# A change to a kernel

A Trainium2 kernel in raw Bass. Each change is traced through the code before it is run; then its result is given, and at the end why.

## The inputs

From the reference program:

~~~python
D_MODEL = 1024
BATCH = 1
SEQ = 1024
DEPTH = 1
N_META = 16
D_MIX = D_MODEL
RWKV_W = D_MIX // 2
RWKV_HEAD = 64
RWKV_HEADS = RWKV_W // RWKV_HEAD
DECAY_RANK = 64
AAA_RANK = 64
GATE_RANK = 160
LRU_W = D_MIX - RWKV_W
LRU_BLOCKS = 8
LRU_BLOCK = LRU_W // LRU_BLOCKS
CONV_WIDTH = 4
LRU_C = 8.0
N_GROUPS = 4
EXPERTS_PER_GROUP = 8
N_EXPERTS = N_GROUPS * EXPERTS_PER_GROUP
TOP_K = 2
D_EXPERT = 512
MOE_BLOCK = 128
LN_EPS = 1e-5
GN_EPS = 64e-5
DEEPNORM_ALPHA = (2 * DEPTH) ** 0.25
DEEPNORM_BETA = (8 * DEPTH) ** -0.25
OFF_R = 0
OFF_K = OFF_R + RWKV_W
OFF_V = OFF_K + RWKV_W
OFF_W = OFF_V + RWKV_W
OFF_A = OFF_W + DECAY_RANK
OFF_G = OFF_A + AAA_RANK
RWKV_COLS = OFF_G + GATE_RANK
OFF_LX = RWKV_COLS
OFF_LG = OFF_LX + LRU_W
N_IN = OFF_LG + LRU_W
kernel_name = "hymba_rwkv7_rglru_hmoe_deepnorm"
F32 = jnp.float32
~~~

## The kernel

This version passes the check below. Parts that the changes do not touch are left out, as marked.

~~~python
from contextlib import ExitStack
import concourse.bass as bass
from concourse import mybir
F32 = mybir.dt.float32
BF16 = mybir.dt.bfloat16
F16 = mybir.dt.float16
I32 = mybir.dt.int32
U32 = mybir.dt.uint32
ALU = mybir.AluOpType
ACT = mybir.ActivationFunctionType
AXX = mybir.AxisListType.X
D = 1024
SEQ = 1024
META = 16
P = 128
KD = D // P
NT = SEQ // P
HEAD = 64
PAIRS = 4
CH = 64
NCH = 17
TP = NCH * CH
# ... lines 23 to 28 left out
N_RWKV = 1824
# ... lines 30 to 42 left out
        self.sem, self.names = sem, list(names)
    def at(self, turn, name):
        return turn * len(self.names) + (self.names.index(name) + 1)
def build(nc, a, out, scratch):
    ctx = ExitStack()
    with ctx:
# ... lines 49 to 53 left out
        class Region:
            def __init__(self, at):
                self.at = at
            def take(self, *shape):
# ... lines 58 to 65 left out
                elif len(shape) == 3:
                    v = v.rearrange("p (a b c) -> p a b c", b=shape[1], c=shape[2])
                return v
        R = Region(0)
        ident = R.take(P)
        blk = R.take(2, HEAD)
        ident2 = R.take(HEAD)
        m_strict = R.take(2, HEAD)
        m_incl = R.take(HEAD)
        m_sub = R.take(5, 2 * HEAD).rearrange("p l (h c) -> p l h c", c=HEAD)
        m_supT = R.take(2, HEAD)
# ... lines 77 to 80 left out
        mu = R.take(15)
        prm = R.take(12, 4)
        ln0c = R.take(2, KD)
        (P_W0, P_A0, P_KK, P_KA, P_RK, P_GG, P_GB, P_CB, P_BR, P_BI, P_LAM, P_K1) = range(12)
        cw = R.take(4, 4)
# ... lines 86 to 92 left out
        wc = R.take(PAIRS, NCH)
        wlr = R.take(512)
        BASE = R.at
        AR = R.take(PAIRS, 2, TP)
        BT = R.take(PAIRS, TP)
        KT = R.take(PAIRS, TP)
        VT = R.take(PAIRS, TP)
        BON = R.take(PAIRS, TQ)
# ... lines 101 to 122 left out
        wrg = VT[:, 0, 0:512].rearrange("p (j c) -> p j c", c=P)
        wig = VT[:, 0, 512:1024].rearrange("p (j c) -> p j c", c=P)
        LA = VT[:, 1, 0:TQ]
        YL = VT[:, 2, 0:SEQ]
        YZ = KT[:, 0, 0:D]
        XL = VT[:, 3, 0:1044]
# ... lines 129 to 131 left out
        s_const = sem("s_const")
        s_prm = sem("s_prm")
        s_gate_w = sem("s_gate_w")
        s_const_done = sem("s_const_done")
        s_lnp = sem("s_lnp")
        s_xin = [sem(f"s_xin{i}") for i in range(2)]
        s_ln = Steps(sem("s_ln"), ["st0", "st1", "agg", "rstd", "xhat"])
        s_std = sem("s_std")
        s_hf = sem("s_hf")
        s_tp = sem("s_tp")
        s_ht, s_hl = sem("s_ht"), sem("s_hl")
        s_whi, s_wlo = sem("s_whi"), sem("s_wlo")
        s_hst = [sem(f"s_hst{i}") for i in range(2)]
        s_yz, s_yzd = sem("s_yz"), sem("s_yzd")
        s_zcol = sem("s_zcol")
        s_setup = sem("s_setup")
        s_hp, s_absl, s_expl, s_c8 = sem("s_hp"), sem("s_absl"), sem("s_expl"), sem("s_c8")
        def cols(kind, j):
            base = {"r": 0, "k": 512, "v": 1024, "lx": N_RWKV, "gl": N_RWKV + 512}
            if kind == "z":
                return (1536 + P * j, P if j < 2 else 32)
            return base[kind] + P * j, P
# ... lines 154 to 163 stand in the diff
        s_job = sem("s_job")
        SHIFTED = [j for j in JOBS if j[0] in ("z", "r", "k", "v")]
        def bank(job, rows=P):
            s = J[job] % 2
            return ps[0:rows, 3 * s:3 * s + 3, 0:SEG]
        def seg3(v):
            return v.rearrange("p (s c) -> p s c", c=SEG)
        s_gelu = sem("s_gelu")
        s_uev = sem("s_uev")
        s_udif = sem("s_udif")
        s_ush = sem("s_ush")
        s_zact = sem("s_zact")
        s_zg = sem("s_zg")
        LRU_D = Steps(sem("s_lrud"), ["c0", "c1", "c2", "c3", "gr", "m2", "gi", "ga", "gb", "scan", "y"])
        s_lx = sem("s_lx")
        LRU_A = Steps(sem("s_lrua"), ["gr", "gi", "la", "gs", "ln", "rc", "sq"])
        s_yst = sem("s_yst")
        PR_D = Steps(sem("s_prd"), ["sg", "cs", "csx", "a", "kk", "ssm", "kkn", "kc", "k2", "q", "bon",
                                    "b0", "b", "k", "r", "at"])
        PR_A = Steps(sem("s_pra"), ["sg", "a", "sq", "iw", "ln", "rt", "w63", "wx", "w"])
        s_z0 = sem("s_z0")
        RC = Region(AFTER)
        slot = []
        for s in range(2):
            d = {n: RC.take(PAIRS, 2, HEAD) for n in
                 ("Ab", "Bb", "Kb", "Vb",
                  "Mb", "Nb",
                  "Db", "Tb", "Pb",
                  "Vtb", "Xb", "Zb",
# ... lines 193 to 196 left out
            slot.append(d)
        SB = [RC.take(PAIRS, 2, HEAD) for _ in range(2)]
# ... lines 199 to 206 left out
        CB = [Steps(sem(f"s_cb{s}"), ["SB"]) for s in range(2)]
# ... lines 208 to 216 left out
        GN_D = Steps(sem("s_gnd"), ["n", "aff", "bon", "g"])
# ... lines 218 to 221 left out
        RF = Region(BASE + PAIRS * 2 * TP)
# ... lines 223 to 323 left out
        def first(n):
            return isinstance(n, int) and n == 0
        def shifted(kind, j):
            if kind == "r":
                return AR[:, j, 1, PAD:TP]
            if kind == "k":
                return KT[:, j, PAD:TP]
            if kind == "v":
                return VT[:, j, PAD:TP]
            return (Z0[:, 1:TQ], TM[0][:, 1:TQ], TM[1][0:32, 1:TQ])[j]
        def finish(pl, g, ti):
            b = ti % 2
            pl.wait_ge(O_D.sem, O_D.at(ti, "xhat"))
            g.tensor_tensor(o_x[b], o_x[b], lng, ALU.mult).then_inc(O_P.sem, 1)
            pl.wait_ge(O_P.sem, O_P.at(ti, "gain"))
            g.tensor_tensor(o_x[b], o_x[b], lnb, ALU.add).then_inc(O_P.sem, 1)
        @block.sync
        def _(sp):
            for ti in range(NT + 1):
                b = ti % 2
                if ti >= 2:
                    sp.wait_ge(s_ln.sem, s_ln.at(ti - 2, "xhat"))
                src = meta_d if ti == 0 else x_d[0, (ti - 1) * P:ti * P, :]
                sp.dma_start(xb[b][0:rows(ti), :], src).then_inc(s_xin[b], 16)
                if ti == 1:
                    for n, j in enumerate(WTILES[0:2]):
# ... lines 350 to 355 stand in the diff
                sp.dma_start(wraw[n % 2][:, :, 0:w],
                             a["w_in"][0, :, c0:c0 + w].rearrange("(k p) c -> p k c", p=P)).then_inc(s_w[n % 2], 16)
            sp.wait_ge(s_wlo, len(WTILES))
            sp.dma_start(lng, a["ln1_g"].to_broadcast([P, D])).then_inc(s_ln1, 16)
            sp.dma_start(lnb, a["ln1_b"].to_broadcast([P, D])).then_inc(s_ln1, 16)
            for s in range(2):
                last = (NCH - 1 - s) // 2
                sp.wait_ge(CE[s].sem, CE[s].at(last, "YS"))
                sp.wait_ge(CA[s].sem, CA[s].at(last, "Y"))
            sp.wait_ge(CD[0].sem, CD[0].at((NCH - 1) // 2, "Q"))
            sp.wait_ge(CB[1].sem, CB[1].at((NCH - 1) // 2 - 1, "SB"))
            sp.wait_ge(s_yst, 16 * 4)
            sp.dma_start(wgu[:, 0, :], a["w_g_up"][0, 0:P, :]).then_inc(s_wgu, 16)
            sp.dma_start(wgu[0:32, 1, :], a["w_g_up"][0, P:GATE, :]).then_inc(s_wgu, 16)
            sp.dma_start(yl, ylru_dram.rearrange("(j p) t -> p j t", p=P)).then_inc(s_yl, 16)
            sp.dma_start(wo, a["w_out"][0].rearrange("(k p) n -> p k n", p=P)).then_inc(s_wo, 16)
            sp.wait_ge(GN_D.sem, GN_D.at(2 * PAIRS - 1, "g"))
            sp.dma_start(wr[:, :, 0:NG], a["w_router_grp"][0].rearrange("(k p) n -> p k n", p=P)).then_inc(s_wr, 16)
            sp.dma_start(wr[:, :, NG:NG + NE], a["w_router_exp"][0].rearrange("(k p) n -> p k n", p=P)).then_inc(s_wr, 16)
            sp.dma_start(br[:, 0:NG], a["b_router_grp"].to_broadcast([P, NG])).then_inc(s_wr, 16)
            sp.dma_start(br[:, NG:NG + NE], a["b_router_exp"].to_broadcast([P, NE])).then_inc(s_wr, 16)
            for row, name in ((ln0g, "ln0_g"), (ln0b, "ln0_b")):
# ... lines 378 to 385 left out
            def weights(n, e):
                srcs = (("w_exp_gate", KD), ("w_exp_up", KD), ("w_exp_down", KF))
                for k, (name, kk) in enumerate(srcs):
                    if first(n):
# ... lines 390 to 405 left out
                with sp.If(n_over > j):
                    sp.wait_ge(s_yo[j % 2], 16 * (NE // 2 + j // 2 + 1))
            for ti in range(NT):
                b = ti % 2
                if ti >= 2:
                    sp.wait_ge(O_D.sem, O_D.at(ti - 2, "xhat"))
                sp.dma_start(hr[b], h1_dram[ti * P:(ti + 1) * P, :]).then_inc(s_hr[b], 16)
                if ti >= 1:
                    sp.wait_ge(O_P.sem, O_P.at(ti - 1, "bias"))
                    sp.dma_start(out[0, (ti - 1) * P:ti * P, :], o_x[1 - b]).then_inc(s_out[1 - b], 16)
            sp.wait_ge(O_P.sem, O_P.at(NT - 1, "bias"))
            sp.dma_start(out[0, (NT - 1) * P:NT * P, :], o_x[(NT - 1) % 2]).then_inc(s_out[(NT - 1) % 2], 16)
            for b in range(2):
                sp.wait_ge(s_out[b], 16 * (NT // 2))
        @block.gpsimd
        def _(pl):
            g = nc.gpsimd
            count = [0]
            def const(ins):
                count[0] += 1
                ins.then_inc(s_const, 1)
                pl.wait_ge(s_const, count[0])
# ... lines 428 to 453 stand in the diff
                                      pattern=[[1, P]], channel_multiplier=-1))
                const(g.memset(XL[:, 0:3], 0.0))
                const(g.memset(reset, 1.0))
                const(g.memset(reset[:, CH - Q0:CH - Q0 + CH * (NCH - 2) + 1:CH], 0.0))
                for m in (blk, m_strict, m_supT, ident2, m_sub):
                    const(g.memset(m, 0.0))
                for h in range(2):
                    rws = slice(h * HEAD, (h + 1) * HEAD)
                    const(g.memset(blk[rws, h, :], 1.0))
                    const(g.affine_select(out=m_incl[rws, :], in_=ones[rws, 0:HEAD], compare_op=ALU.is_ge, fill=0.0,
                                          base=0, pattern=[[1, HEAD]], channel_multiplier=-1))
                    const(g.affine_select(out=m_strict[rws, h, :], in_=ones[rws, 0:HEAD], compare_op=ALU.is_gt, fill=0.0,
                                          base=0, pattern=[[1, HEAD]], channel_multiplier=-1))
                    const(g.affine_select(out=ident2[rws, :], in_=ident2[rws, :], compare_op=ALU.not_equal, fill=1.0,
                                          base=0, pattern=[[-1, HEAD]], channel_multiplier=1))
                    odd = m_supT[rws, h, :].rearrange("p (a b) -> p a b", b=2)[:, :, 1]
                    const(g.affine_select(out=odd, in_=odd, compare_op=ALU.not_equal, fill=1.0,
                                          base=0, pattern=[[-2, HEAD // 2]], channel_multiplier=1))
                for l in LV:
                    w = 2 << l
                    n = HEAD // (2 * w)
                    for h in range(2):
                        rws = slice(h * HEAD, (h + 1) * HEAD)
                        even = m_sub[rws, l, h, :].rearrange("p (a b c) -> p a b c", b=2, c=w)[:, :, 0, :]
                        const(g.memset(even, 1.0))
                        const(g.affine_select(out=even, in_=even, compare_op=ALU.is_ge, fill=0.0, base=-w,
                                              pattern=[[-2 * w, n], [0, w]], channel_multiplier=1))
                        const(g.affine_select(out=even, in_=even, compare_op=ALU.is_ge, fill=0.0, base=2 * w - 1,
                                              pattern=[[2 * w, n], [0, w]], channel_multiplier=-1))
                g.memset(lamt[:, 4, :], 1.0 / 19).then_inc(s_const_done, 1)
            def rest(ti):
                r = rows(ti)
                c0 = 1 if ti == 0 else XQ + (ti - 1) * P
                pl.wait_ge(s_ht, ti + 1)
                g.tensor_tensor(hT[1][:, :, c0:c0 + r], ht32[ti % 2][:, :, 0:r], hT[0][:, :, c0:c0 + r],
                                ALU.subtract).then_inc(s_hl, 1)
            for ti in range(NT + 1):
                if ti:
                    pl.wait_ge(s_ln.sem, s_ln.at(ti, "xhat"))
# ... lines 493 to 498 stand in the diff
                pl.dma_start(ylru_dram[j * P:(j + 1) * P, :], YL).then_inc(s_yst, 16)
            g.memset(YZ, 0.0).then_inc(s_yz, 1)
            pl.wait_ge(s_yz, 1)
            pl.dma_start(y_dram[NE * P:NBLK * P, :].rearrange("(b p) n -> p b n", p=P),
                         YZ.rearrange("p (o n) -> p o n", o=1).to_broadcast([P, OVER, D])).then_inc(s_yzd, 16)
            for j in range(3):
                lru_store(j)
            for n, (kind, j) in enumerate(SHIFTED):
                pl.wait_ge(s_uev, n + 1)
                r = cols(kind, j)[1]
                if (kind, j) == ("z", 2):
                    lru_store(3)
                if (kind, j) == ("r", 0):
                    pl.wait_ge(s_yst, 16 * 4)
                    pl.wait_ge(s_yzd, 16)
                    for arr in (AR[:, :, 0, 0:PAD], AR[:, :, 1, 0:PAD], BT[:, :, 0:PAD], KT[:, :, 0:PAD], VT[:, :, 0:PAD]):
                        g.memset(arr, 0.0).then_inc(s_z0, 1)
                dst = shifted(kind, j)
                g.tensor_tensor(dst, UB[0:r, n % 2, 0:TQ - 1], UB[0:r, n % 2, 1:TQ], ALU.subtract).then_inc(s_udif, 1)
            def blocks(dst, src):
                return g.tensor_tensor(dst, src.rearrange("p a (o c) -> p a o c", o=1).to_broadcast([P, PAIRS, 2, HEAD]),
                                       blk.rearrange("p (o h) c -> p o h c", o=1).to_broadcast([P, PAIRS, 2, HEAD]), ALU.mult)
            def prep(s, n, c):
                d = slot[s]
                if not first(n):
# ... lines 524 to 535 stand in the diff
            turn((0,), (NCH - 1) // 2, NCH - 1)
            pl.wait_ge(GN_D.sem, GN_D.at(2 * PAIRS - 1, "g"))
            g.iota(i4, pattern=[[1, NE]], base=0, channel_multiplier=0, allow_small_or_imprecise_dtypes=True).then_inc(s_rtc, 1)
            g.iota(th7, pattern=[[P, 7]], base=P, channel_multiplier=0, allow_small_or_imprecise_dtypes=True).then_inc(s_rtc, 1)
            g.iota(j16, pattern=[[1, OVER]], base=0, channel_multiplier=0, allow_small_or_imprecise_dtypes=True).then_inc(s_rtc, 1)
            g.iota(tokid, pattern=[[P, NT]], base=0, channel_multiplier=1).then_inc(s_rtc, 1)
            g.memset(ztab, 0.0).then_inc(s_rtc, 1)
            pl.wait_ge(s_rtc, 5)
            pl.dma_start(tok_dram.rearrange("(p b) o -> p (b o)", p=P), ztab.bitcast(I32)).then_inc(s_zt, 16)
            pl.wait_ge(s_ln1, 32)
            pl.wait_ge(s_ln0, 32)
            def residual(ti):
                b = ti % 2
                pl.wait_ge(s_hin[b], 16 * (ti // 2 + 1))
                g.tensor_tensor(hb[b], hb[b], ln0g, ALU.mult).then_inc(F_H.sem, 1)
                pl.wait_ge(F_H.sem, F_H.at(ti, "gain"))
                g.tensor_tensor(hb[b], hb[b], ln0b, ALU.add).then_inc(F_H.sem, 1)
            residual(0)
            for ti in range(NT):
                b = ti % 2
                if ti + 1 < NT:
                    residual(ti + 1)
                pl.wait_ge(F_D.sem, F_D.at(ti, "xhat"))
# ... lines 559 to 570 left out
            with nc.allow_non_contiguous_dma(reason="slot table to columns"):
# ... lines 572 to 616 left out
        def _(dv):
# ... lines 618 to 628 left out
            for ti in range(NT + 1):
                b, r = ti % 2, rows(ti)
                dv.wait_ge(s_xin[b], 16 * (ti // 2 + 1))
                for hf in range(2):
                    own(s_ln, ti, f"st{hf}", v.bn_stats(out=st6[0:r, hf, :], in_=xb[b][0:r, hf * 512:(hf + 1) * 512]))
                v.bn_aggr(out=mv[0:r, :], in_=st6[0:r, :, :].rearrange("p a b -> p (a b)")).then_inc(s_ln.sem, 1)
                dv.wait_ge(s_std, ti + 1)
                own(s_ln, ti, "rstd", v.reciprocal(rstd[0:r, 1:2], rstd[0:r, 0:1]))
                if ti >= 2:
                    dv.wait_ge(s_tp, 2 * (ti - 1))
                    if ti >= 3:
                        dv.wait_ge(s_hst[b], 16 * ((ti - 1) // 2))
                own(s_ln, ti, "xhat", v.tensor_scalar(xh[b][0:r, :], xb[b][0:r, :], mv[0:r, 0:1], rstd[0:r, 1:2],
                                                      ALU.subtract, ALU.mult))
            def split(n):
                w = cols(*WTILES[n])[1]
                dv.wait_ge(s_whi, n + 1)
                v.scalar_tensor_tensor(out=wbuf[n % 2][1][:, :, 0:w], in0=wraw[n % 2][:, :, 0:w], scalar=W_UP,
                                       in1=wbuf[n % 2][0][:, :, 0:w], op0=ALU.mult, op1=ALU.subtract).then_inc(s_wlo, 1)
            split(0)
            split(1)
            dv.wait_ge(s_tp, 2 * (NT + 1))
            for b in range(2):
                dv.wait_ge(s_hst[b], 16 * (NT // 2))
            v.memset(Z0[:, 0:1], 0.0).then_inc(s_zcol, 1)
            dv.wait_ge(s_prm, 16 * 15)
            dv.wait_ge(s_const_done, 1)
            for q, n in enumerate((P_W0, P_A0, P_BR, P_BI)):
                once(v.tensor_scalar(hprm[:, q, :], prm[:, n, :], 0.5, None, ALU.mult))
            once(v.tensor_scalar(prm[:, P_K1, :], prm[:, P_KA, :], -1.0, 1.0, ALU.mult, ALU.add))
            once(v.tensor_scalar(lamt[:, 0, :], prm[:, P_LAM, :], -1.0, None, ALU.mult))
            once(v.tensor_tensor(lamt[:, 0, :], lamt[:, 0, :], prm[:, P_LAM, :], ALU.min))
            v.tensor_scalar(lamt[:, 5, :], prm[:, P_LAM, :], 0.0, None, ALU.min).then_inc(s_absl, 1)
            dv.wait_ge(s_absl, 1)
            dv.wait_ge(s_expl, 1)
            once(v.tensor_scalar(lamt[:, 2, :], lamt[:, 1, :], 2.0, None, ALU.add))
            once(v.reciprocal(lamt[:, 3, :], lamt[:, 2, :]))
            once(v.tensor_tensor(lamt[:, 2, :], lamt[:, 1, :], lamt[:, 3, :], ALU.mult))
            once(v.tensor_tensor(lamt[:, 3, :], lamt[:, 2, :], lamt[:, 2, :], ALU.mult))
            for q in range(8, -1, -1):
                once(v.tensor_tensor(lamt[:, 4, :], lamt[:, 4, :], lamt[:, 3, :], ALU.mult))
                once(v.tensor_scalar(lamt[:, 4, :], lamt[:, 4, :], 1.0 / (2 * q + 1), None, ALU.add))
            once(v.tensor_tensor(lamt[:, 4, :], lamt[:, 4, :], lamt[:, 2, :], ALU.mult))
            once(v.tensor_scalar(lamt[:, 4, :], lamt[:, 4, :], -2.0, None, ALU.mult))
            once(v.tensor_tensor(lamt[:, 4, :], lamt[:, 4, :], lamt[:, 5, :], ALU.add))
            once(v.tensor_scalar(c8[:, 0, :], lamt[:, 4, :], 8.0, None, ALU.mult))
            v.tensor_scalar(c8[:, 1, :], lamt[:, 4, :], -8.0, None, ALU.mult).then_inc(s_c8, 1)
            def conv(j):
                dv.wait_ge(s_lx, j + 1)
                own(LRU_D, j, "c0", v.tensor_scalar(XC, XL[:, 0:TQ], cw[:, 0, j:j + 1], prm[:, P_CB, j:j + 1], ALU.mult, ALU.add))
                for w in range(1, 4):
                    own(LRU_D, j, f"c{w}", v.scalar_tensor_tensor(out=XC, in0=XL[:, w:w + TQ], scalar=cw[:, w, j:j + 1], in1=XC,
# ... lines 681 to 696 left out
            def shift(kind, j):
# ... lines 698 to 702 left out
                dst = shifted(kind, j)
                v.scalar_tensor_tensor(out=dst, in0=dst, scalar=mu[0:r, q:q + 1], in1=UB[0:r, n % 2, 1:TQ],
                                       op0=ALU.mult, op1=ALU.add).then_inc(s_ush, 1)
                dv.wait_ge(s_ush, n + 1)
            def pair(p, part):
                jb = J
                kt = KT[:, p, Q0:TP]
                if part == 0:
                    dv.wait_ge(PR_A.sem, PR_A.at(p, "sg"))
                    own(PR_D, p, "sg", v.tensor_scalar(SG, SG, 0.5, 0.5, ALU.mult, ALU.add))
                    own(PR_D, p, "cs", v.tensor_tensor_scan(out=CS, data0=reset, data1=SG, initial=0.0, op0=ALU.mult, op1=ALU.add))
                    own(PR_D, p, "csx", v.tensor_tensor(SG, CS, SG, ALU.subtract))
                    dv.wait_ge(PR_A.sem, PR_A.at(p, "a"))
                    own(PR_D, p, "a", v.tensor_scalar(AA, AA, 0.5, 0.5, ALU.mult, ALU.add))
                    dv.wait_ge(s_z0, 5)
                    own(PR_D, p, "kk", v.tensor_scalar(KK, kt, prm[:, P_KK, p:p + 1], None, ALU.mult))
                if part == 1:
                    dv.wait_ge(s_job, jb[("ss", p)] + 1)
                    own(PR_D, p, "ssm", v.tensor_scalar(seg3(T7), bank(("ss", p)), 1e-24, None, ALU.max))
                    dv.wait_ge(PR_A.sem, PR_A.at(p, "rt"))
                    own(PR_D, p, "kkn", v.tensor_tensor(KK, KK, T7, ALU.mult))
                    own(PR_D, p, "kc", v.tensor_scalar(T7, AA, prm[:, P_KA, p:p + 1], prm[:, P_K1, p:p + 1], ALU.mult, ALU.add))
                    own(PR_D, p, "k2", v.tensor_tensor(kt, kt, T7, ALU.mult))
                    own(PR_D, p, "q", v.scalar_tensor_tensor(out=T7, in0=AR[:, p, 1, Q0:TP], scalar=prm[:, P_RK, p:p + 1], in1=kt,
                                                             op0=ALU.mult, op1=ALU.mult))
                if part == 2:
                    dv.wait_ge(s_job, jb[("bon", p)] + 1)
                    own(PR_D, p, "bon", v.tensor_tensor(seg3(BON[:, p, :]), bank(("bon", p)), seg3(VT[:, p, Q0:TP]), ALU.mult))
                    own(PR_D, p, "b0", v.tensor_tensor(AA, AA, KK, ALU.mult))
                    dv.wait_ge(PR_A.sem, PR_A.at(p, "iw"))
                    own(PR_D, p, "b", v.tensor_tensor(BT[:, p, Q0:TP], AA, E1, ALU.mult))
                    own(PR_D, p, "k", v.tensor_tensor(kt, kt, E1, ALU.mult))
                    dv.wait_ge(PR_A.sem, PR_A.at(p, "w"))
                    own(PR_D, p, "r", v.tensor_tensor(AR[:, p, 1, Q0:TP], AR[:, p, 1, Q0:TP], E1, ALU.mult))
                    dv.wait_ge(PR_A.sem, PR_A.at(p, "wx"))
                    own(PR_D, p, "at", v.scalar_tensor_tensor(out=AR[:, p, 0, Q0:TP], in0=KK, scalar=-1.0, in1=SG,
                                                              op0=ALU.mult, op1=ALU.mult))
            for job in JOBS:
# ... lines 741 to 755 left out
                if kind == "aa":
                    pair(j, 0)
                if kind == "ss":
                    pair(j, 1)
                if kind == "bon":
# ... lines 761 to 765 left out
            def st(m):
                return m.rearrange("p (o c) -> p o c", o=1).to_broadcast([P, PAIRS, HEAD])
            def bd(m):
                return m.rearrange("p (o h) c -> p o h c", o=1).to_broadcast([P, PAIRS, 2, HEAD])
            def dup(x4):
                return x4.rearrange("p a (o c) -> p a o c", o=1).to_broadcast([P, PAIRS, 2, HEAD])
            def quad(b0):
                return ps[:, b0, 0:512].rearrange("p (a h c) -> p a h c", h=2, c=HEAD)
            def solve_start(s, n):
                d, B, cd = slot[s], 4 * s, CD[s]
                dv.wait_ge(CM[s].sem, CM[s].at(n, "MB"))
                own(cd, n, "T0a", masked(d["Tb"], dup(quad(B)[:, :, 0, :]), bd(m_supT)))
                own(cd, n, "T0", v.tensor_tensor(d["Tb"], d["Tb"], bd(ident.rearrange("p (h c) -> p h c", c=HEAD)), ALU.add))
                own(cd, n, "Mb", masked(d["Mb"], dup(quad(B)[:, :, 0, :]), bd(m_strict)))
                own(cd, n, "Mr", masked(d["RB"][:, :, 0, :], quad(B)[:, :, 1, :], st(m_incl)))
            def k_masks(s, n):
                d, B, cd = slot[s], 4 * s, CD[s]
# ... lines 783 to 785 left out
            def level_p(s, n, l):
                d, B, cd = slot[s], 4 * s, CD[s]
                dv.wait_ge(CE[s].sem, CE[s].at(n, f"P{l}"))
                own(cd, n, f"P{l}", masked(d["Pb"], quad(B), bd(m_sub[:, l, :, :])))
            def level_d(s, n, l):
                d, B, cd = slot[s], 4 * s, CD[s]
# ... lines 792 to 797 left out
            def through(s, n, c):
                d, B, cd = slot[s], 4 * s, CD[s]
# ... lines 800 to 803 left out
            def state_t(s, n):
                dv.wait_ge(CE[s].sem, CE[s].at(n, "YS"))
                own(CD[s], n, "S", masked(slot[s]["Sb"], dup(quad(4 * s + 3)[:, :, 1, :]), bd(blk)))
            def state(s, n, c):
                dv.wait_ge(CE[s].sem, CE[s].at(n, "St"))
                own(CB[s], n, "SB", v.tensor_tensor(
                    SB[1 - s].rearrange("p a h c -> p a (h c)"), ps[:, 4 * s + 2, :].rearrange("p (a x) -> p a x", a=PAIRS),
                    wc[:, :, bass.ds(c, 1)].to_broadcast([P, PAIRS, P]), ALU.mult))
            def turn(slots_, n, c):
                if 1 in slots_:
                    solve_start(1, n)
                if not first(n):
# ... lines 816 to 823 left out
                for k, s in enumerate(slots_):
# ... lines 825 to 841 left out
            def centre(n):
                dv.wait_ge(GN_M, n + 1)
                y = half_pair(n)
                v.scalar_tensor_tensor(out=y, in0=ps[:, 4 * (n % 2), :], scalar=-1.0 / HEAD, in1=y,
# ... lines 846 to 848 left out
            for n in range(2 * PAIRS):
                if n + 1 < 2 * PAIRS:
# ... lines 851 to 855 left out
                own(GN_D, n, "aff", v.tensor_scalar(y, y, prm[:, P_GG, p:p + 1], prm[:, P_GB, p:p + 1], ALU.mult, ALU.add))
                own(GN_D, n, "bon", v.tensor_tensor(y, y, BON[:, p, XQ + hf * 512:XQ + hf * 512 + 512], ALU.add))
# ... lines 858 to 978 left out
            def turn(s, n, more=True):
                if more:
                    rest(1 - s, n + 1, 0)
                if not first(n):
# ... lines 983 to 989 left out
                if not first(n):
# ... lines 991 to 1031 left out
        def _(ac):
# ... lines 1033 to 1067 left out
            for job in JOBS:
                kind, j = job
                if kind in ("ss", "bon"):
# ... lines 1071 to 1114 left out
                if kind == "dec":
                    if j:
                        ac.wait_ge(PR_D.sem, PR_D.at(j - 1, "at"))
                    f(seg3(SG), bank(job), ACT.Tanh, bias=hprm[:, 0, j:j + 1], scale=0.5).then_inc(PR_A.sem, 1)
                if kind == "aa":
                    f(seg3(AA), bank(job), ACT.Tanh, bias=hprm[:, 1, j:j + 1], scale=0.5).then_inc(PR_A.sem, 1)
                    ac.wait_ge(PR_D.sem, PR_D.at(j, "kk"))
                    f(T7, KK, ACT.Square).then_inc(PR_A.sem, 1)
                    f(E1, CS, ACT.Exp, scale=DECAY).then_inc(PR_A.sem, 1)
                nxt = JOBS[J[job] + 1] if J[job] + 1 < len(JOBS) else None
                while nxt and nxt[0] in ("ss", "bon"):
                    p = nxt[1]
                    if nxt[0] == "ss":
                        ac.wait_ge(PR_D.sem, PR_D.at(p, "ssm"))
# ... lines 1129 to 1131 left out
                    else:
                        f(wc[:, p, :], CS[:, HEAD - 1 - Q0:TQ:CH], ACT.Exp, scale=-DECAY).then_inc(PR_A.sem, 1)
                        f(SG, SG, ACT.Exp, scale=-DECAY).then_inc(PR_A.sem, 1)
                        ac.wait_ge(PR_D.sem, PR_D.at(p, "k"))
                        f(E1, CS, ACT.Exp, scale=-DECAY).then_inc(PR_A.sem, 1)
                    nxt = JOBS[J[nxt] + 1] if J[nxt] + 1 < len(JOBS) else None
            def quad(b0):
                return ps[:, b0, :].rearrange("p (a h c) -> p a h c", h=2, c=HEAD)
            def turn(slots_, n, c):
                def take(s, step, dst, src, when=None):
                    ac.wait_ge(CE[s].sem, CE[s].at(n, when or step))
                    f(dst, src, ACT.Copy).then_inc(CA[s].sem, 1)
                def blocks(s, step, dst_of, src_of, when=None):
                    ac.wait_ge(CE[s].sem, CE[s].at(n, when or step))
                    for h in range(2):
                        rws = slice(h * HEAD, (h + 1) * HEAD)
                        last = f(dst_of(rws, h), src_of(rws, h), ACT.Copy)
                    last.then_inc(CA[s].sem, 1)
                def diagonal(m):
                    return lambda rws, h: m[rws, :, h, :]
                def column(m, k):
                    return lambda rws, h: m[rws, :, k, :]
                for s in slots_:
                    take(s, "D0", slot[s]["Db"], quad(4 * s + 3))
                for l in LV:
                    if l:
                        for s in slots_:
                            take(s, f"T{l}", slot[s]["Tb"], quad(4 * s + 2))
                    for s in slots_:
                        d, from_ = slot[s], quad(4 * s + 3)
                        if l == 0:
                            take(s, "Vt", d["Vtb"], from_)
                        else:
# ... lines 1165 to 1170 stand in the diff
                for k, s in enumerate(slots_):
# ... lines 1172 to 1178 stand in the diff
            turn((0,), (NCH - 1) // 2, NCH - 1)
            def squares(n):
                ac.wait_ge(GN_C, n + 1)
                f(gsq[n % 2], AR[:, n // 2, 1, CH + (n % 2) * 512:CH + (n % 2) * 512 + 512], ACT.Square).then_inc(GN_S, 1)
            squares(0)
            for n in range(2 * PAIRS):
                if n + 1 < 2 * PAIRS:
                    squares(n + 1)
                ac.wait_ge(GN_V, n + 1)
                if n >= 2:
                    ac.wait_ge(GN_D.sem, GN_D.at(n - 2, "n"))
                f(gsd[n % 2], ps[:, 4 * (n % 2) + 1, :], ACT.Ln, scale=1.0 / HEAD, bias=eps[:, 1:2]).then_inc(GN_A.sem, 1)
                ac.wait_ge(GN_A.sem, GN_A.at(n, "ln"))
                f(gsd[n % 2], gsd[n % 2], ACT.Exp, scale=-0.5).then_inc(GN_A.sem, 1)
            def copy_h(ti):
                for hf in range(2):
                    ac.wait_ge(F_E.sem, F_E.at(ti, f"t{hf}"))
                    f(h1T[ti % 2][:, 4 * hf:4 * hf + 4, :], ps[:, 4 + hf, :].rearrange("p (k c) -> p k c", c=P),
                      ACT.Copy).then_inc(F_C.sem, 1)
            for ti in range(NT):
                if ti:
                    copy_h(ti - 1)
# ... lines 1201 to 1224 left out
            def turn(s, n, more=True):
# ... lines 1226 to 1228 left out
                if not first(n):
# ... lines 1230 to 1234 left out
                if not first(n):
# ... lines 1236 to 1265 left out
        def _(pe):
# ... lines 1267 to 1278 left out
            def emptied(job):
# ... lines 1280 to 1282 left out
                elif kind == "lx":
                    pe.wait_ge(s_lx, j + 1)
                elif kind in ("gr", "gi"):
                    pe.wait_ge(LRU_A.sem, LRU_A.at(j, kind))
                elif kind in ("z", "r", "k", "v"):
                    pe.wait_ge(s_uev, SHIFTED.index(job) + 1)
                elif kind == "dec":
                    pe.wait_ge(PR_A.sem, PR_A.at(j, "sg"))
                elif kind == "aa":
                    pe.wait_ge(PR_A.sem, PR_A.at(j, "a"))
                elif kind == "ss":
                    pe.wait_ge(PR_D.sem, PR_D.at(j, "ssm"))
                else:
                    pe.wait_ge(PR_D.sem, PR_D.at(j, "bon"))
            pe.wait_ge(s_hl, NT + 1)
            pe.wait_ge(s_zcol, 2)
            for n, job in enumerate(JOBS):
                kind, j = job
                if n >= 2:
                    emptied(JOBS[n - 2])
                if job in WTILES:
                    w = WTILES.index(job)
                    width = cols(kind, j)[1]
                    pe.wait_ge(s_wlo, w + 1)
                    wt = wbuf[w % 2]
                    for k in range(KD):
                        for a_, b_ in ((0, 0), (0, 1), (1, 0)):
                            for q in range(3):
                                last = mm(bank(job, width)[:, q, :], wt[a_][:, k, 0:width], hT[b_][:, k, q * SEG:(q + 1) * SEG],
                                          start=k == 0 and a_ == b_, stop=k == KD - 1 and a_ == 1)
                else:
                    if kind in ("gr", "gi"):
                        pe.wait_ge(s_gate_w, 64)
                        pe.wait_ge(LRU_D.sem, LRU_D.at(j, "c3"))
                        lhs, rhs = (wrg if kind == "gr" else wig)[:, j, :], XC
                    elif kind in ("dec", "aa"):
                        pe.wait_ge(s_zact, 1)
                        pe.wait_ge(s_prm, 16 * 15)
                        h = slice(0, 64) if kind == "dec" else slice(64, 128)
                        lhs, rhs = wlr[h, j * P:(j + 1) * P], Z0[h, :]
                    elif kind == "ss":
                        pe.wait_ge(PR_A.sem, PR_A.at(j, "sq"))
                        pe.wait_ge(s_const_done, 1)
                        lhs, rhs = blk.rearrange("p h c -> p (h c)"), T7
                    else:
                        pe.wait_ge(PR_D.sem, PR_D.at(j, "q"))
                        lhs, rhs = blk.rearrange("p h c -> p (h c)"), T7
                    for q in range(3):
                        last = mm(bank(job)[:, q, :], lhs, rhs[:, q * SEG:(q + 1) * SEG], start=True, stop=True)
                last.then_inc(s_job, 1)
            def pair(m, p):
                return m[:, p, :, :].rearrange("p h c -> p (h c)")
            def products(s, k, lefts_rights):
                for p in range(PAIRS):
                    for q, (lh, rh) in enumerate(lefts_rights):
                        last = mm(ps[:, 4 * s + k, p * P:(p + 1) * P], pair(lh, p), pair(rh, p),
                                  start=q == 0, stop=q == len(lefts_rights) - 1)
                last.then_inc(CE[s].sem, 1)
            def transposes(s, k, m):
                for p in range(PAIRS):
                    last = tr(ps[:, 4 * s + k, p * P:(p + 1) * P], pair(m, p), ident)
                last.then_inc(CE[s].sem, 1)
            def scores(s, k, n, c):
                name = "BK"[k]
                pe.wait_ge(CP[s].sem, CP[s].at(n, name))
                for p in range(PAIRS):
                    last = mm(ps[:, 4 * s + k, p * P:(p + 1) * P], pair(slot[s][name + "b"], p),
                              AR[:, p, :, bass.ds(c * CH, CH)], start=True, stop=True)
                last.then_inc(CM[s].sem, 1)
            def turn(slots_, n, c):
                def W(st_, name, m=None):
                    pe.wait_ge(st_.sem, st_.at(n if m is None else m, name))
# ... lines 1355 to 1357 left out
                for s in slots_:
                    W(CD[s], "T0")
                    if not first(n):
                        W(CA[s], "Y", n - 1)
                    transposes(s, 3, slot[s]["Tb"])
                    if s == 0 and not first(n):
                        W(CD[1], "S", n - 1)
                        transposes(1, 2, slot[1]["Sb"])
                for l in LV:
                    for s in slots_:
# ... lines 1368 to 1372 left out
                        products(s, 0, [(slot[s]["Mb"], slot[s]["Db"])])
                    if l:
                        for s in slots_:
                            if l == 1 and not first(n):
                                W(CB[s], "SB", n - 1)
                            transposes(s, 2, slot[s]["Db"])
                    for s in slots_:
                        if l:
                            W(CA[s], ("Vt", "Bt", "NV", "Kt")[l - 1])
                        if l == 2:
                            W(CD[s], "Nb")
                            products(s, 3, [(slot[s]["Nb"], slot[s]["Vtb"])])
                        else:
                            name = ("V", "B", None, "K", "A")[l]
                            W(CP[s], name)
                            transposes(s, 3, slot[s][name + "b"])
                    for s in slots_:
                        if l == 0:
                            W(CD[s], "Mk")
                        W(CD[s], f"P{l}")
                        if l:
                            W(CA[s], f"T{l}")
                        if l < LV[-1]:
                            products(s, 1, [(slot[s]["Tb"], slot[s]["Pb"])])
                        else:
                            products(s, 1, [(slot[s]["Pb"], slot[s]["Tb"])])
                for s in slots_:
                    W(CD[s], "T5")
                    W(CA[s], "At")
                    products(s, 0, [(slot[s]["Tb"], slot[s]["AN"])])
                for s in slots_:
                    W(CA[s], "X")
                    products(s, 1, [(slot[s]["Xb"], slot[s]["RB"])])
                for s in slots_:
                    if s == 1:
                        scores(0, 0, n + 1, c + 2)
                        W(CD[0], "S")
# ... lines 1410 to 1422 stand in the diff
            turn((0, 1), 0, 0)
            with pe.Fori(1, (NCH - 1) // 2) as i:
                turn((0, 1), i, i * 2)
            turn((0,), (NCH - 1) // 2, NCH - 1)
            pe.wait_ge(s_wgu, 32)
            pe.wait_ge(s_zg, 2)
            for s in range(2):
                pe.wait_ge(CA[s].sem, CA[s].at((NCH - 1) // 2 - s, "Y"))
            sums = blk.rearrange("p h c -> p (h c)")
            def mean(n):
                if n >= 2:
                    pe.wait_ge(GN_C, n - 1)
                mm(ps[:, 4 * (n % 2), :], sums, AR[:, n // 2, 1, CH + (n % 2) * 512:CH + (n % 2) * 512 + 512],
                   start=True, stop=True).then_inc(GN_M, 1)
            def variance(n):
                pe.wait_ge(GN_S, n + 1)
                if n >= 2:
                    pe.wait_ge(GN_A.sem, GN_A.at(n - 2, "ln"))
                mm(ps[:, 4 * (n % 2) + 1, :], sums, gsq[n % 2], start=True, stop=True).then_inc(GN_V, 1)
            def gates_(n):
                p, B = n // 2, 4 * (n % 2)
                cs = slice((n % 2) * 512, (n % 2) * 512 + 512)
# ... lines 1445 to 1450 left out
            for n in range(1, 2 * PAIRS):
# ... lines 1452 to 1454 left out
            variance(2 * PAIRS - 1)
# ... lines 1456 to 1469 left out
            pe.wait_ge(GN_D.sem, GN_D.at(2 * PAIRS - 1, "g"))
# ... lines 1471 to 1473 left out
            for ti in range(NT):
# ... lines 1475 to 1477 left out
                for hf in range(2):
                    for k in range(KD):
                        y = AR[:, k, 1, CH + ti * P:CH + (ti + 1) * P] if k < PAIRS else yl[:, k - PAIRS, ti * P:(ti + 1) * P]
# ... lines 1481 to 1489 left out
            def rows_in(s, n):
                pe.wait_ge(s_xg[s], (n - s) * 8 + 16)
                if not first(n):
# ... lines 1493 to 1504 left out
            def gate(s, n):
                pe.wait_ge(V_X, n + 1)
                pe.wait_ge(s_lo[0], n + 1)
                if not first(n):
                    pe.wait_ge(A_S, n)
                split_product(ps[:, 2, :], xT[s], wsp[s][0], KD, slice(0, FE)).then_inc(E_G, 1)
            def up(s, n):
                pe.wait_ge(s_lo[1], n + 1)
                if not first(n):
                    pe.wait_ge(V_M, n)
                split_product(ps[:, 3, :], xT[s], wsp[s][1], KD, slice(0, FE)).then_inc(E_U, 1)
            def turned(s, n):
                pe.wait_ge(V_M, n + 1)
                if not first(n):
# ... lines 1519 to 1523 left out
            def down(s, n):
                pe.wait_ge(V_H, n + 1)
                pe.wait_ge(s_lo[2], n + 1)
                if not first(n):
# ... lines 1528 to 1532 left out
            def turn(s, n, more=True):
                gate(s, n)
                if not first(n):
# ... lines 1536 to 1539 left out
                if not first(n):
# ... lines 1541 to 1560 left out
_INS = ["x", "meta", "ln0_g", "ln0_b", "w_in", "mu_shift", "w0", "w_decay_up", "a0", "w_a_up", "w_g_up", "k_k", "k_a", "r_k",
        "gn_g", "gn_b", "conv_w", "conv_b", "w_rg", "b_rg", "w_ig", "b_ig", "lru_lambda", "w_out", "ln1_g", "ln1_b",
# ... lines 1563 to 1587 left out
~~~

## The check

Each version is built for the chip and then run in the instruction-level simulator with its race detector on. The run must end, and the outputs must be finite and agree with the reference within bounds. A version can fail by a data race, a semaphore race, a deadlock, NaN or inf, wrong values, a read of memory that it has not written, or a refusal by the build. The simulator fills memory that was never written with NaN and refuses most reads of bytes that still belong to an earlier tile.

## Change 1, to the kernel above

~~~diff
--- before.py
+++ after.py
@@ -154,10 +154,10 @@
         JOBS = ([("gl", j) for j in range(4)]
                 + [("lx", 0), ("lx", 1), ("gr", 0), ("gi", 0), ("lx", 2), ("gr", 1), ("gi", 1), ("lx", 3),
                    ("gr", 2), ("gi", 2), ("z", 0), ("z", 1), ("gr", 3), ("gi", 3), ("z", 2)]
-                + [("r", 0), ("k", 0), ("v", 0)])
+                + [("r", 0), ("k", 0)])
         for p in range(PAIRS):
-            nxt = [("r", p + 1), ("k", p + 1), ("v", p + 1)] if p + 1 < PAIRS else []
-            JOBS += [("dec", p), ("aa", p)] + nxt[0:1] + [("ss", p)] + nxt[1:2] + [("bon", p)] + nxt[2:]
+            nxt = [("r", p + 1), ("k", p + 1)] if p + 1 < PAIRS else []
+            JOBS += [("dec", p), ("aa", p), ("v", p), ("ss", p)] + nxt[0:1] + [("bon", p)] + nxt[1:2]
         J = {j: n for n, j in enumerate(JOBS)}
         WTILES = [j for j in JOBS if j[0] in ("gl", "lx", "z", "r", "k", "v")]
         s_w = [sem(f"s_w{i}") for i in range(2)]
@@ -350,6 +350,16 @@
                         c0, w = cols(*j)
                         sp.dma_start(wraw[n][:, :, 0:w],
                                      a["w_in"][0, :, c0:c0 + w].rearrange("(k p) c -> p k c", p=P)).then_inc(s_w[n], 16)
+            names = ["w0", "a0", "k_k", "k_a", None, "gn_g", "gn_b", "conv_b", "b_rg", "b_ig", "lru_lambda"]
+            with nc.allow_non_contiguous_dma(reason="parameters to columns"):
+                for n, name in enumerate(names):
+                    src = a["r_k"].rearrange("o h n -> o (h n)") if name is None else a[name]
+                    sp.dma_start(prm[:, n, :], src[0].rearrange("(j p) -> p j", p=P)).then_inc(s_prm, 16)
+                sp.dma_start(cw, a["conv_w"][0].rearrange("w (j p) -> p w j", p=P)).then_inc(s_prm, 16)
+                sp.dma_start(mu[:, 0:14], a["mu_shift"][0, 0:14 * P].rearrange("(j p) -> p j", p=P)).then_inc(s_prm, 16)
+                sp.dma_start(mu[0:32, 14:15], a["mu_shift"][0, 14 * P:N_RWKV].rearrange("(p j) -> p j", j=1)).then_inc(s_prm, 16)
+            sp.dma_start(wlr[0:64, :], a["w_decay_up"][0]).then_inc(s_prm, 16)
+            sp.dma_start(wlr[64:128, :], a["w_a_up"][0]).then_inc(s_prm, 16)
             for n, j in enumerate(WTILES[2:], 2):
                 sp.wait_ge(s_wlo, n - 1)
                 c0, w = cols(*j)
@@ -428,26 +438,11 @@
             with nc.allow_non_contiguous_dma(reason="parameters to columns"):
                 for n, name in enumerate(("ln0_g", "ln0_b")):
                     pl.dma_start(ln0c[:, n, :], a[name].rearrange("(k p) -> p k", p=P)).then_inc(s_lnp, 16)
-            names = ["w0", "a0", "k_k", "k_a", None, "gn_g", "gn_b", "conv_b", "b_rg", "b_ig", "lru_lambda"]
-            with nc.allow_non_contiguous_dma(reason="parameters to columns"):
-                for n, name in enumerate(names):
-                    src = a["r_k"].rearrange("o h n -> o (h n)") if name is None else a[name]
-                    pl.dma_start(prm[:, n, :], src[0].rearrange("(j p) -> p j", p=P)).then_inc(s_prm, 16)
-                pl.dma_start(cw, a["conv_w"][0].rearrange("w (j p) -> p w j", p=P)).then_inc(s_prm, 16)
-                pl.dma_start(mu[:, 0:14], a["mu_shift"][0, 0:14 * P].rearrange("(j p) -> p j", p=P)).then_inc(s_prm, 16)
-                pl.dma_start(mu[0:32, 14:15], a["mu_shift"][0, 14 * P:N_RWKV].rearrange("(p j) -> p j", j=1)).then_inc(s_prm, 16)
-            pl.dma_start(wlr[0:64, :], a["w_decay_up"][0]).then_inc(s_prm, 16)
-            pl.dma_start(wlr[64:128, :], a["w_a_up"][0]).then_inc(s_prm, 16)
             const(g.memset(ident, 0.0))
             const(g.affine_select(out=ident, in_=ident, compare_op=ALU.not_equal, fill=1.0, base=0,
                                   pattern=[[-1, P]], channel_multiplier=1))
             const(g.memset(eps[:, 0:1], LN_EPS))
             const(g.memset(eps[:, 1:2], GN_EPS))
-            const(g.memset(VT[:, 0, 0:1024], 0.0))
-            for dst, name in ((wrg, "w_rg"), (wig, "w_ig")):
-                for h in range(2):
-                    pl.dma_start(dst[h * HEAD:(h + 1) * HEAD, :, h * HEAD:(h + 1) * HEAD],
-                                 a[name][0].rearrange("(j h) i c -> h i j c", h=2)[h]).then_inc(s_gate_w, 16)
             def masks():
                 const(g.memset(ones, 1.0))
                 const(g.affine_select(out=ltri, in_=ones, compare_op=ALU.is_gt, fill=0.0, base=0,
@@ -493,6 +488,11 @@
                     pl.dma_start(h_dram[(ti - 1) * P:ti * P, :], xh[ti % 2]).then_inc(s_hst[ti % 2], 16)
                     rest(ti - 1)
             rest(NT)
+            const(g.memset(VT[:, 0, 0:1024], 0.0))
+            for dst, name in ((wrg, "w_rg"), (wig, "w_ig")):
+                for h in range(2):
+                    pl.dma_start(dst[h * HEAD:(h + 1) * HEAD, :, h * HEAD:(h + 1) * HEAD],
+                                 a[name][0].rearrange("(j h) i c -> h i j c", h=2)[h]).then_inc(s_gate_w, 16)
             masks()
             def lru_store(j):
                 pl.wait_ge(LRU_D.sem, LRU_D.at(j, "y"))
@@ -524,12 +524,15 @@
                     pl.wait_ge(CE[s].sem, CE[s].at(n - 1, "At"))
                 for name, src in (("B", BT), ("K", KT), ("V", VT), ("A", AR[:, :, 0, :])):
                     blocks(d[name + "b"], src[:, :, bass.ds(c * CH, CH)]).then_inc(CP[s].sem, 1)
-            pl.wait_ge(PR_D.sem, PR_D.at(PAIRS - 1, "at"))
-            for m in (SB[0], slot[0]["Xb"], slot[0]["Zb"], slot[1]["Xb"], slot[1]["Zb"]):
-                g.memset(m, 0.0).then_inc(s_z0, 1)
+            def zeros():
+                for m in (SB[0], slot[0]["Xb"], slot[0]["Zb"], slot[1]["Xb"], slot[1]["Zb"]):
+                    g.memset(m, 0.0).then_inc(s_z0, 1)
             def turn(slots_, n, c):
                 for k, s in enumerate(slots_):
                     prep(s, n, c + k)
+                    if s == 0 and first(n):
+                        zeros()
+            pl.wait_ge(PR_D.sem, PR_D.at(PAIRS - 1, "at"))
             turn((0, 1), 0, 0)
             with pl.Fori(1, (NCH - 1) // 2) as i:
                 turn((0, 1), i, i * 2)
@@ -1165,6 +1168,8 @@
                             name, to = (None, ("Bt", column(d["RB"], 1)), ("NV", column(d["AN"], 1)),
                                         ("Kt", column(d["RK"], 1)), ("At", column(d["AN"], 0)))[l]
                             blocks(s, name, to, diagonal(from_))
+                if first(n):
+                    ac.wait_ge(s_z0, 10)
                 for s in slots_:
                     blocks(s, "X", diagonal(slot[s]["Xb"]), column(quad(4 * s), 0), "XZ")
                     blocks(s, "Z", diagonal(slot[s]["Zb"]), column(quad(4 * s), 1), "XZ")
@@ -1172,7 +1177,6 @@
                     if 1 in slots_:
                         ac.wait_ge(CD[s].sem, CD[s].at(n, "S"))
                     take(s, "Y", AR[:, :, 1, bass.ds((c + k) * CH, CH)], quad(4 * s + 3)[:, :, 0, :], "YS")
-            ac.wait_ge(s_z0, 10)
             turn((0, 1), 0, 0)
             with ac.Fori(1, (NCH - 1) // 2) as i:
                 turn((0, 1), i, i * 2)
@@ -1410,13 +1414,14 @@
                         transposes(0, 2, slot[0]["Sb"])
                         scores(0, 1, n + 1, c + 2)
                         W(CB[0], "SB")
-                    elif not first(n):
+                    elif first(n):
+                        pe.wait_ge(s_z0, 10)
+                    else:
                         W(CB[1], "SB", n - 1)
                     W(CA[s], "Z")
                     W(CD[s], "Q")
                     products(s, 3, [(slot[s]["Zb"], slot[s]["RB"]), (slot[s]["Vtb"], slot[s]["RK"]),
                                     (SB[s], slot[s]["QG"])])
-            pe.wait_ge(s_z0, 10)
             pe.wait_ge(PR_D.sem, PR_D.at(PAIRS - 1, "at"))
             scores(0, 0, 0, 0)
             scores(0, 1, 0, 0)
~~~

### Trace

1. The diff, hunk by hunk.
 - JOBS: `("v",0)` leaves the opening group, and each pair becomes dec, aa, v(p), ss, r(p+1), bon, k(p+1). This alters J and bank parity.
 - SP: the sixteen parameter DMAs (prm, cw, mu, wlr; s_prm) now sit after the input-tile loop.
 - Pool: the same DMAs are removed, and the VT[:,0,0:1024] memset with the gate-weight DMAs leaves the start.
 - Pool: that memset and those four DMAs (s_gate_w) go after `rest(NT)`.
 - Pool: the five zero memsets (SB[0], Xb, Zb; s_z0 6..10) move between prep of slot 0 and prep of slot 1.
 - ACT: `wait_ge(s_z0, 10)` moves from before the first turn to before the X copies.
 - PE: the same wait moves from before `scores(0, 0, 0, 0)` to before the last products of slot 0.

2. Job order written out. JOBS[0:19] is unchanged, then r0=19, k0=20, dec0=21, aa0=22, v0=23, ss0=24, r1=25, bon0=26, k1=27, dec1=28, aa1=29, v1=30. The tail is dec3=42, aa3=43, v3=44, ss3=45, bon3=46. The old list had also 4+15+3+3*7+4=47 entries, so none is lost. WTILES has 4+4+3+12=23 in both.

3. Are operands ready where they are consumed? `pair(0,0)` at aa0 reads KT[:,0], shifted at job 20. Part 1 reads AR[:,0,1], shifted at job 19. Part 2 reads `VT[:, p, Q0:TP]`, shifted at job 23, before bon0 at 26, and the shift ends with `dv.wait_ge(s_ush, n + 1)`. For p=3, v3 at 44 precedes bon3 at 46. Every operand comes first.

4. PSUM banks. `bank` uses J%2, and PE calls `emptied(JOBS[n - 2])`. v0 (23) waits for dec0's predecessor in its set, dec0 (21), through `PR_A.at(j, "sg")`. ss0 (24) waits for aa0 "a"; r1 (25) for v0's s_uev; bon0 (26) for ss0 "ssm"; k1 (27) for r1; dec1 (28) for bon0 "bon". At the end ss3 waits for aa3 and bon3 for v3. `SHIFTED.index(job)` follows the new order, as does Pool's enumeration, so s_uev, s_udif and s_ush counts agree.

5. Can ACT, DVE, Pool and PE wait in a circle in the new order? After aa0, ACT's `nxt` is v0, so the while loop is skipped. v0's evacuation follows, and then ss0 is handled with its wait for "ssm". DVE runs pair(0,0), shift v0, pair(0,1). Shift v0 needs Pool's udif, which needs only s_uev of v0, already given by ACT before it waits for "ssm". For bon0, ACT has evacuated r1 first, and DVE's part 2 follows shift r1. In the tail, v3 is followed by ss3 and bon3 in one while loop: "ssm" comes after shift v3, "k" in part 2. "kk" needs `s_z0` 5, which Pool raises at r0, earlier than v0. No circle appears. The evacuation lines and the split calls inside the job loops are left out; the spacing of weight jobs (one after aa, one after ss, one after bon) is what it was, and only the last pair differs.

6. Does v(p)'s destination still hold something? VT[:,0] has wrg and wig, VT[:,1] LA, VT[:,2] YL, VT[:,3] XL. v jobs come after r0 in Pool's order, where `pl.wait_ge(s_yst, 16 * 4)` stands, and YL's four stores imply that the four LRU blocks are complete. Later writing of VT only lengthens that distance.

7. Parameter DMAs on SP. Count: 11 names + cw + two mu + two wlr = 16? The list: 11+1+2+2=16, while waiters use 16*15.

8. Correction check of step 7: names holds w0, a0, k_k, k_a, None, gn_g, gn_b, conv_b, b_rg, b_ig, lru_lambda = 11; then cw 12, mu[:,0:14] 13, mu[0:32] 14, wlr twice 15 and 16. So sixteen DMAs add 256, and both printed waits, on DVE and PE, ask for 240.

9. Does 240 of 256 let a reader through early? On Pool the same sixteen were issued and the same 240 awaited, before LayerNorm of nine tiles had begun, so the readers came far later in time. A DMA posts its increments per engine, and `s_prm >= 240` can be met by various subsets: any fifteen full DMAs, or partials. The Trainium skill's DMA page says that only the full count shows that all data landed and that completion is not FIFO per issuing engine. So DVE's `hprm`/`lamt` reads of prm, and PE's read of wlr, are not formally ordered behind the sixteenth DMA. Under the old placement the same formal gap exists, yet that version passes: either a left-out line waits for 256 or the real landing times decide.

10. How do the times compare now? SP issues them after `sp.wait_ge(s_ln.sem, s_ln.at(6, "xhat"))` and the ninth tile. DVE reaches `dv.wait_ge(s_prm, 16 * 15)` after ln of tiles 7 and 8, two splits, all transposes and the h stores. Sixteen issues with about 2 µs of completion can now end near this wait, where formerly they were long done. DVE's first reads are prm columns, early in the list. The sixteenth is `wlr[64:128, :]`, read by PE at aa0, job 22, long after some twenty matmul jobs. A detector going by time of landing finds nothing for wlr. For prm, 240 needs 240 of 256 increments, and a prm DMA missing one engine's increment while later ones are complete is possible but narrow. A detector going by semaphore order would object to both placements equally.

11. Legality on SP. Destinations are tiles from the F32 region, with no transpose and no accumulate. 128x4 columns make 512 small descriptors over 16 engines, 32 each, far under 65,535. mu has 1,792. The dtype of inputs is not printed in full; w_in, router and ln1 already load by SP.

12. Gate weights. `const(memset)` waits its own completion, then four DMAs give 64; PE waits 64 before gr0, at job 10. Pool reaches this after `rest(NT)`, which needs only s_ht. VT[:,0] has no printed writer between. s_const's fifth increment is now late: a left-out waiter wanting 5 before the transposes would hang; ident and eps occupy counts 1 to 4, and the waiting lines are left out.

13. Zeros. Pool still waits for `PR_D.at(PAIRS - 1, "at")` first. SB[0] is read by PE only at the last products of slot 0, behind `pe.wait_ge(s_z0, 10)`; slot 1 follows in order. Xb and Zb are written by ACT after its wait, and PE reads them after `W(CA[s], "X")` and `W(CA[s], "Z")`. DVE's write of SB[0] (slot 1's state) comes a turn later. ACT's earlier writes in the turn follow CE, and PE entered behind PR_D "at". Pool's zeros wait on nothing, so no hang; symbolic n in Fori gives `first(n)` False.

14. Weighing. Job order, banks, zero tiles and gate weights close on printed lines. The riskiest new access is DVE's read of prm and PE's read of wlr behind a wait of 240 with sixteen increments of 16; `pe.wait_ge(s_prm, 16 * 15)` itself does not close it, though the distance to aa0 does in time. The unchanged waits already stood with the passing placement. Passing is the likelier forecast, with a race second.

Verdict before the run: it passes the check (chance of passing: 76 in 100).

### Result

The version failed with a semaphore race.

~~~text
SemaphoreRace: DVE (I-1887) waits for semaphore $101 s_prm >= 240, which can be met by SP (I-70) (incremented it to 16), SP (I-71) (incremented it to 32), SP (I-72) (incremented it to 48), SP (I-73) (incremented it to 64), SP (I-74) (incremented it to 80), SP (I-75) (incremented it to 96), SP (I-76) (incremented it to 112), SP (I-77) (incremented it to 128), SP (I-78) (incremented it to 144), SP (I-79) (incremented it to 160), SP (I-80) (incremented it to 176), SP (I-81) (incremented it to 192), SP (I-82) (incremented it to 208), SP (I-83) (incremented it to 224), SP (I-84) (incremented it to 240) and also by SP (I-71) (incremented it to 32), SP (I-72) (incremented it to 48), SP (I-73) (incremented it to 64), SP (I-74) (incremented it to 80), SP (I-75) (incremented it to 96), SP (I-76) (incremented it to 112), SP (I-77) (incremented it to 128), SP (I-78) (incremented it to 144), SP (I-79
~~~

## Trying a fix

Step 9 of the trace found it: DVE I-1887 asks s_prm for 240, which I-70 to I-84 can supply, or other fifteen beginning with I-71 (the message is cut), since SP adds 256. Both printed waits, on DVE and PE, must count all sixteen.

~~~diff
--- before.py
+++ after.py
@@ -655,5 +655,5 @@
                 dv.wait_ge(s_hst[b], 16 * (NT // 2))
             v.memset(Z0[:, 0:1], 0.0).then_inc(s_zcol, 1)
-            dv.wait_ge(s_prm, 16 * 15)
+            dv.wait_ge(s_prm, 16 * 16)
             dv.wait_ge(s_const_done, 1)
             for q, n in enumerate((P_W0, P_A0, P_BR, P_BI)):
@@ -1322,5 +1322,5 @@
                     elif kind in ("dec", "aa"):
                         pe.wait_ge(s_zact, 1)
-                        pe.wait_ge(s_prm, 16 * 15)
+                        pe.wait_ge(s_prm, 16 * 16)
                         h = slice(0, 64) if kind == "dec" else slice(64, 128)
                         lhs, rhs = wlr[h, j * P:(j + 1) * P], Z0[h, :]
~~~

Sixteen DMAs of 16 make 256, so each patched wait can be met in one way only, and it covers every parameter column and both halves of wlr. SP issues all sixteen before its later weight waits, so no circle arises. The risk is a left-out wait on s_prm that still asks for 240, or a second fault in the reordered jobs or moved zeros that this race hid. Passing remains the likelier outcome. Chance of passing: 79 in 100.

The patched version passed the check.

The pass confirms that asking for the full 256 closes the race and that no second fault hid behind it. The patch cures the fault: both waits now count every parameter load, and all of the change stays. The try's claim that the PE wait must also count all sixteen is too strong. The message names only DVE. PE waits for `LRU_D.at(j, "c3")` at gr0, before its first wait on `s_prm`, and DVE raises that step after its own wait, so 256 on DVE already orders all sixteen loads ahead of PE's reads. The PE line was not tested alone, and the patched version was not run on a chip.

## Why change 1 failed

A wait for at least a count of DMA increments may leave out one that the waiter does not already know to have landed only when that increment is ordered after the wait, or after the increments that it counted. The sixteenth load on `sp` was neither.

The old placement was covered otherwise. Pool issued the loads ahead of its `h_dram` stores, and DVE first waits `dv.wait_ge(s_hst[b], 16 * (NT // 2))`. By the Trainium skill's DMA page, on SWDGE all 16 engines post a strongly ordered increment, which lands after every earlier write from that engine. The full `s_hst` counts thus implied all the loads, and PE inherited this through `LRU_D.at(j, "c3")` at gr0. That the checker reasons so is likely.

On a chip, at 240, one engine may lag in all sixteen loads while DVE reads `prm`. The window is narrow, and no chip run shows it.

The trace in hindsight. Step 9 found the missing 16 but went wrong on what it meant: it said that "the same formal gap exists" under the old placement and offered landing times or a left-out line as the reason for the pass. It never asked which other wait covered the remainder. The printed lines answer: Pool's `pl.dma_start(h_dram[(ti - 1) * P:ti * P, :], xh[ti % 2])` came after the parameter loads on the same queue, and DVE awaits `s_hst` in full before it waits on `s_prm`. Moving the loads to `sp` cuts that link.

Step 10 then judged by elapsed time, and its claim that a detector by semaphore order "would object to both placements equally" is wrong for the same reason. Step 14 repeats it with "The unchanged waits already stood with the passing placement". Step 12 also puts gr0 at job 10; it is job 6, which does not bear on the fault. The steps that carried the deciding count, 8 and the first half of 9, hold.

To carry over. When DMAs move to another issuing queue and their semaphore is awaited below its full total, find what ordered the remainder before, such as a full-count wait on later DMAs of the old queue, and check that something still does. If nothing does, wait for the full total, or order the remaining increments after the wait or after the increments that it counts.
